# A change to a kernel

A Trainium2 kernel in Tile. Each change is traced through the code before it is run; then its result is given, and at the end why.

## The inputs

From the reference program:

~~~python
D_MODEL = 1024
BATCH = 1
SEQ = 512
DEPTH = 1
HEAD_DIM = 64
N_HEADS_A = 8
N_KV_A = 2
GROUP_A = N_HEADS_A // N_KV_A
N_HEADS_B = 8
WINDOW = 128
WIN_BLOCK = 128
T5_BUCKETS = 32
T5_MAX_DIST = 128
GRID_W = 64
NA_ROWS = 8
NA_COLS = 16
PEER_HEADS = 8
PEER_KEYS = 128
N_EXPERTS = PEER_KEYS * PEER_KEYS
PEER_QDIM = 256
PEER_HALF = PEER_QDIM // 2
PEER_TOPK = 16
PEER_CHUNK = 128
EPS = 1e-6
NEG = -1e30
W_QA = N_HEADS_A * HEAD_DIM
W_KVA = N_KV_A * HEAD_DIM
W_B = N_HEADS_B * HEAD_DIM
D_MIX = W_QA + W_B
D_IN = W_QA + 2 * W_KVA + 3 * W_B
IN_SPLITS = [W_QA, W_QA + W_KVA, W_QA + 2 * W_KVA, W_QA + 2 * W_KVA + W_B, W_QA + 2 * W_KVA + 2 * W_B]
A_Q_HEADS = 8
A_KV_HEADS = 2
A_GROUP = A_Q_HEADS // A_KV_HEADS
B_HEADS = 4
B_V_DIM = 2 * HEAD_DIM
A_Q = A_Q_HEADS * HEAD_DIM
A_KV = A_KV_HEADS * HEAD_DIM
B_QK = B_HEADS * 2 * HEAD_DIM
B_V = B_HEADS * B_V_DIM
MIX_WIDTH = A_Q + B_V
IN_WIDTH = A_Q + 2 * A_KV + 2 * B_QK + B_V
D_FF = 4 * D_MODEL
ROPE_THETA = 10000.0
def setup_inputs(seed=0):
    out = dict(first_inputs(seed))
    for name, value in second_inputs(seed + 1).items():
        if name != "x":
            out[name + "_2"] = value
    return out
def setup_inputs(seed=0):
    import zlib
    import numpy as np
    out = dict(_drawn_inputs(seed))
    spreads = {}
    factors = {'norm1_g': 4.501,
     'sink_a': 8.0,
     'out_norm_a': 4.168,
     'out_norm_b': 4.125,
     'a_q_norm_g_2': 8.0,
     'a_k_norm_g_2': 8.0,
     'b_q_norm_g_2': 5.29,
     'b_k_norm_g_2': 7.051,
     'lambda_q1_2': 5.926,
     'lambda_k1_2': 4.593,
     'lambda_q2_2': 4.564,
     'lambda_k2_2': 8.0}
    for name, (base, spread) in spreads.items():
        noise = np.random.default_rng([zlib.crc32(name.encode()), seed]).standard_normal(out[name].shape)
        drawn = base * np.exp(spread * noise) if base else spread * noise
        out[name] = __import__('jax').numpy.asarray(drawn.astype(out[name].dtype))
    for name, factor in factors.items():
        out[name] = (out[name] * factor).astype(out[name].dtype)
    return out
~~~

## The kernel

This version passes the check below. Parts that the changes do not touch are left out, as marked.

~~~python
from contextlib import ExitStack, contextmanager, nullcontext
import numpy as np
import concourse.bass as bass
import concourse.tile as tile
from concourse import mybir
F32 = mybir.dt.float32
F32R = mybir.dt.float32r
F16 = mybir.dt.float16
U32 = mybir.dt.uint32
I32 = mybir.dt.int32
AF = mybir.ActivationFunctionType
ALU = mybir.AluOpType
AX = mybir.AxisListType
PSUM = bass.MemoryType.PSUM
P = 128
T = 512
D = 1024
KD = 8
EPS = 1e-6
NEG = -1e30
ROWS, COLS = 8, 64
NCH = 128
GRP = 8
NPRE = 44
EARLY = 0
AT = 1
def _groups():
    pre, fresh = [list(range(*r, 2)) for r in ((0, NPRE), (NPRE, NCH))]
    ngrp, out = NCH // GRP, []
    for g in range(ngrp):
        n = 1 if g == 0 else (len(pre) + ngrp - g - 1) // (ngrp - g)
        pairs = [pre.pop(0) for _ in range(n)]
        pairs += [fresh.pop(0) for _ in range(GRP // 2 - n)]
        out.append([c + j for c in pairs for j in range(2)])
    assert not pre and not fresh
    return out
GROUPS = _groups()
RSQRT_SEED = float(0x5F3759DF)
BOFF = [0, 2, 5, 8, 10]
GSC = 2.0 ** 15
BAND = [(0, 2), (0, 3), (1, 4), (2, 4)]
VEC_COLS = {
    "b_ada": (0, 48), "norm1_g": (48, 8), "norm2_g": (56, 8), "final_g": (64, 8),
    "attn_norm_g_2": (72, 8), "mlp_norm_g_2": (80, 8), "out_norm_a": (88, 4),
    "out_norm_b": (92, 4), "sink_a": (96, 8), "b_subln_g_2": (104, 1),
}
NVEC = 105
def build(tc, a, out, stop=None, tap=None):
    nc = tc.nc
    PE, V, S, G = nc.tensor, nc.vector, nc.scalar, nc.gpsimd
# ... lines 51 to 53 left out
    def nm(s):
        cnt[0] += 1
        return f"{s}_{cnt[0]}"
    def taps(name, ap):
        if tap and name in tap:
            st(tap[name], ap)
    def f(ap):
        return ap.bitcast(F32)
    def bc(ap, axis, shape):
        return ap.unsqueeze(axis).broadcast_to(shape)
    with (
        tc.tile_pool(name="const", bufs=1) as cp,
        tc.tile_pool(name="act", bufs=1) as actp,
        tc.tile_pool(name="w", bufs=1) as wp,
        tc.tile_pool(name="ps", bufs=2, space=PSUM) as pp,
        tc.tile_pool(name="dr", bufs=1, space=bass.MemoryType.DRAM) as dp,
    ):
        phase = [None]
        PSB = {"mm": 2, "S": 3, "T": 2, "O": 1}
        def psum(tag="mm"):
            return pp.tile([P, T], F32, name=nm("p" + tag), tag=tag, bufs=PSB[tag])
        TB = {"sq": 2, "nt": 2, "ot": 2, "g": 2, "acc": 2}
        pools = {}
        def scoped(key, **kw):
            es = ExitStack()
            pools[key] = es.enter_context(tc.tile_pool(name=nm(key), **kw))
            return es
        def big(name="g"):
            tag = name if name in TB else "g"
            return pools["tmp"].tile([P, T], F32, name=nm(name), tag=tag, bufs=TB[tag])
        def small(name, n=4):
            return cp.tile([P, n], F32, name=nm(name), tag=f"sm{n}", bufs=4 if n == 16 else 12)
        def tmp(name, shape=(P, T), dt=F32, bufs=2):
            return phase[0].tile(list(shape), dt, name=nm(name), tag=name, bufs=bufs)
        ident = cp.tile([P, P], F32, name="ident")
        ones = cp.tile([P, P], F32, name="ones")
        vec = cp.tile([P, NVEC], F32, name="vec")
        ada = cp.tile([P, 48], F32, name="ada")
        rrs = cp.tile([P, T], F32, name="rrs")
        xt = cp.tile([P, KD, T], F32, name="xt")
        ah = actp.tile([P, KD, T], F32R, name="ah")
        al = actp.tile([P, KD, T], F32R, name="al")
        def vcol(name):
            o, n = VEC_COLS[name]
            return vec[:, o:o + n]
        def rawtile():
            return wp.tile([P, 1024], F32, name=nm("wr"), tag="wr", bufs=3)
        def wtile():
            return wp.tile([P, 1024], F32R, name=nm("w"), tag="w", bufs=6)
        def load_split(src, dst=None):
            raw = rawtile()
            hi, lo = dst or (wtile(), wtile())
            ld(raw, src)
            S.copy(hi, raw)
            G.tensor_tensor(lo, raw, f(hi), op=ALU.subtract)
            return hi, lo
        def mm3(ps, wh, wl, xh, xl, first, last):
            PE.matmul(ps, wh, xh, start=first, stop=False)
            PE.matmul(ps, wh, xl, start=False, stop=False)
            PE.matmul(ps, wl, xh, start=False, stop=last)
        firsts = []
        def start(srcs, ws=None):
            ws = ws or [load_split(s) for s in srcs]
            ps, done = [], []
            def go(order=range(KD), tail=False):
                if not ps:
                    ps.extend(psum(t) for t in ("mm", "mm", "S", "O")[:len(ws)])
                n = len(done)
                last = n + len(order) == KD
                steps = [(k, j) for k in order[:-2 if tail else None] for j in range(len(ws))]
                if tail:
                    steps += [(k, j) for j in range(len(ws)) for k in order[-2:]]
                for k, j in steps:
                    (hi, lo), c = ws[j], slice(k * P, (k + 1) * P)
                    mm3(ps[j], hi[:, c], lo[:, c], ah[:, k], al[:, k],
                        not n and k == order[0], last and k == order[-1])
                done.extend(order)
                if len(done) == KD:
                    firsts.extend(ps)
            return go
        def linear_t(src, tag="mm", queued=True):
            if firsts and queued:
                return firsts.pop(0)
            hi, lo = load_split(src)
            ps = psum(tag)
            for k in range(KD):
                c = slice(k * P, (k + 1) * P)
                mm3(ps, hi[:, c], lo[:, c], ah[:, k], al[:, k], k == 0, k == KD - 1)
            return ps
        def to_rows(ps):
            sb = big("cp")
            S.copy(sb, ps)
            pr = psum("mm")
            for t in range(4):
                PE.transpose(pr[:, t * P:(t + 1) * P], sb[:, t * P:(t + 1) * P], ident)
            return pr
        def rsqrt(y, v, scale, src=None):
            V.tensor_scalar(v, v if src is None else src, scale, EPS, op0=ALU.mult, op1=ALU.add)
            V.tensor_scalar(y.bitcast(I32), v.bitcast(I32), 1, None, op0=ALU.logical_shift_right)
            V.tensor_scalar(y.bitcast(I32), y.bitcast(I32), -1.0, RSQRT_SEED, op0=ALU.mult, op1=ALU.add)
            t = small("nr", max(8, v.shape[1]))[:, :v.shape[1]]
            for _ in range(3):
                V.scalar_tensor_tensor(t, y, -0.5, y, op0=ALU.mult, op1=ALU.mult)
                V.tensor_tensor(t, t, v, op=ALU.mult)
                V.scalar_tensor_tensor(y, t, 1.5, y, op0=ALU.add, op1=ALU.mult)
        class Sums:
            def __init__(self, n, acc=None, tile=None, scale=None, eng=G):
                self.n, self.i, self.acc = n, 0, acc or (lambda: big("acc"))
                self.tile = tile or (lambda: big("sq"))
                self.scale, self.eng = scale, eng
            def add(self, x):
                kw = {} if self.scale is None else {"scale": self.scale[:, self.i:self.i + 1]}
                if self.i == 0:
                    self.acc = self.acc()
                sq = self.acc if self.i == 0 else self.tile()
                S.activation(sq, x, AF.Square, **kw)
                self.i += 1
                if self.i == self.n:
                    self.last = sq
                elif self.i > 1:
                    self.eng.tensor_tensor(self.acc, sq, self.acc, op=ALU.add)
            def columns(self):
                parts = [self.acc] if self.n == 1 else [self.acc, self.last]
                ps = psum("T")
                for t in range(4):
                    for j, p in enumerate(parts):
                        PE.matmul(ps[:, t * P:(t + 1) * P], p[:, t * P:(t + 1) * P], ones,
                                  start=j == 0, stop=j == len(parts) - 1)
                return ps.rearrange("p (t n) -> p t n", t=4)[:, :, 0]
        def spread(y):
            dg = big("dg")
            ps = psum("T")
            for t in range(4):
                c = slice(t * P, (t + 1) * P)
                V.tensor_scalar(dg[:, c], ident, y[:, t:t + 1], None, op0=ALU.mult)
                PE.matmul(ps[:, c], ones, dg[:, c], start=True, stop=True)
            return ps
        def token_rstd(sums, dim):
            v, y = small("v"), small("y")
            rsqrt(y, v, 1.0 / dim, sums.columns())
            return y
        def rstd_of(sums, dim):
            return spread(token_rstd(sums, dim))
        def rstd(tiles, dim):
            sums = Sums(len(tiles))
            for x in tiles:
                sums.add(x)
            return rstd_of(sums, dim)
        def split_to(k, src, bias=None, pool=False):
            if bias is None:
                S.copy(ah[:, k], src)
                (G if pool else V).tensor_tensor(al[:, k], src, f(ah[:, k]), op=ALU.subtract)
            elif pool:
                S.activation(src, src, AF.Identity, bias=bias)
                S.copy(ah[:, k], src)
                G.tensor_tensor(al[:, k], src, f(ah[:, k]), op=ALU.subtract)
            else:
                S.activation(ah[:, k], src, AF.Identity, bias=bias)
                V.scalar_tensor_tensor(al[:, k], src, bias, f(ah[:, k]), op0=ALU.add, op1=ALU.subtract)
        def scaled_to_act(k, gcol):
            if k % 2:
                t = big("nt")
                S.activation(t, xt[:, k], AF.Copy, scale=gcol[:, k:k + 1])
                split_to(k, t, None, True)
            else:
                S.activation(ah[:, k], xt[:, k], AF.Copy, scale=gcol[:, k:k + 1])
                V.scalar_tensor_tensor(al[:, k], xt[:, k], gcol[:, k:k + 1], f(ah[:, k]),
                                       op0=ALU.mult, op1=ALU.subtract)
        def norm_k(k, gcol, rr, shift=None):
            t = big("nt")
            V.scalar_tensor_tensor(t, xt[:, k], gcol[:, k:k + 1], rr, op0=ALU.mult, op1=ALU.mult)
            split_to(k, t, None if shift is None else shift[:, k:k + 1], k % 2 == 1)
        def norm_to_act(gcol, rr, shift=None):
            for k in range(KD):
                norm_k(k, gcol, rr, shift)
        def unperm(ap):
            return ap.rearrange("p (c r) -> p r c", r=ROWS)
        def plain(ap):
            return ap
        def evac_q(pool, ps_rows, view, scale):
            qs = pool.tile([P, T], F32R, name=nm("qs"), tag="qs", bufs=4)
            src = view(ps_rows)
            o = lambda ap: ap.rearrange("p (r c) -> p r c", r=ROWS) if view is unperm else ap
            S.activation(o(qs[0:64]), src, AF.Copy, scale=scale)
            V.scalar_tensor_tensor(o(qs[64:128]), src, scale, o(f(qs[0:64])), op0=ALU.mult, op1=ALU.subtract)
            return qs
        def evac_k(pool, ps_rows, view, tag="ks", bufs=8):
            k1 = pool.tile([P, T], F32R, name=nm("k1"), tag=tag, bufs=bufs)
            k2 = pool.tile([P, T], F32R, name=nm("k2"), tag=tag, bufs=bufs)
            src = view(ps_rows)
            o = lambda ap: ap.rearrange("p (r c) -> p r c", r=ROWS) if view is unperm else ap
            S.copy(o(k1[0:64]), src)
            V.tensor_tensor(o(k1[64:128]), src, o(f(k1[0:64])), op=ALU.subtract)
            S.copy(k2[64:128], f(k1[0:64]))
            V.tensor_copy(k2[0:64], f(k1[64:128]))
            return k1, k2
        def split_v(vst, ps):
            src = ps.rearrange("p (t h d) -> p t h d", t=4, d=64)
            S.copy(vst[:, :, :, 0], src)
            V.tensor_tensor(vst[:, :, :, 1], src, f(vst[:, :, :, 0]), op=ALU.subtract)
        def diag(col):
            d = phase[0].tile([P, P], F32, name=nm("diag"), tag="diag", bufs=4)
            G.tensor_tensor(d, ident, col.broadcast_to([P, P]), op=ALU.mult)
            return d
        def pv_out(po, dst, perm):
            t = big("ot")[0:64]
            S.copy(t, po[64:128])
            i0, i1 = po[0:64], t
            if perm:
                i0 = i0.rearrange("p (r c) -> p r c", r=ROWS)
                i1 = i1.rearrange("p (r c) -> p r c", r=ROWS)
                dst = unperm(dst)
            V.tensor_tensor(dst, i0, i1, op=ALU.add)
        def residual(src, xsrc, gate=None, acc=None, r=None, each=None):
            for n in range(KD):
                x = big("xr")
                ld(x, xsrc[:, n])
                ps = linear_t(src[n])
                if gate is None:
                    V.scalar_tensor_tensor(x, x, vcol("final_g")[:, n:n + 1], r, op0=ALU.mult, op1=ALU.mult)
                    V.tensor_tensor(xt[:, n], ps, x, op=ALU.add)
                else:
                    ins = V.scalar_tensor_tensor(xt[:, n], ps, gate[:, n:n + 1], x, op0=ALU.mult, op1=ALU.add)
                if acc is not None:
                    acc.add(xt[:, n])
                if each is not None:
                    with tc.issue_after(ins.ins):
                        each(n)
        V.memset(ones, 1.0)
        st(ident, a["ident"])
        st(vec, a["vecs"])
        shift1, scale1, gate1 = ada[:, 0:8], ada[:, 8:16], ada[:, 16:24]
        shift2, scale2, gate2 = ada[:, 24:32], ada[:, 32:40], ada[:, 40:48]
        def ada_unit(jt, raw, silu, pool=False):
            ld(raw, a["w_ada"][jt])
            if pool:
                G.tensor_tensor(raw, raw, silu, op=ALU.mult)
                S.activation(raw, raw, AF.Copy, accum_out=ada[:, jt:jt + 1])
            else:
                V.tensor_tensor_reduce(raw, raw, silu, scale=1.0, scalar=0.0, op0=ALU.mult, op1=ALU.add,
                                       accum_out=ada[:, jt:jt + 1])
        def ada_bias(cols):
            V.tensor_tensor(ada[:, cols], ada[:, cols], vcol("b_ada")[:, cols], op=ALU.add)
        tmp_scope = scoped("tmp", bufs=2)
        with tc.tile_pool(name="b1", bufs=1) as bp:
            phase[0] = bp
            ca = bp.tile([P, D], F32, name="ca")
            ld(ca, a["c"])
            S.activation(ca, ca, AF.Silu)
            cd = dp.tile([P, D], F32, name="cd")
            st(cd, ca)
            pt = [[bp.tile([P, 2, 3, 256], F32R, name=f"pt{i}{j}") for j in "hl"] for i in range(2)]
            vsb = bp.tile([P, 4, 8, 2, 64], F32R, name="vsb")
            def spare(n):
                return bp.tile([P, 10 * P], F32, name=nm("ar"), tag=("s", "bb")[n % 2], bufs=2)[:, :D]
# ... lines 309 to 316 left out
            gm = cp.tile([P, 8], F32, name="gm1")
            ws = []
            for k in range(KD):
                for j in range(2):
                    ada_unit(k + 8 * j, spare(j), ca, j == 0 and k % 2 == 1)
                if k < 4:
                    ws.append(load_split(w1[(4, 5, 0, 1)[k]], (wv[:, :1024], wv[:, 1024:2048]) if k == 3 else None))
                ada_bias(slice(k, k + 9, 8))
                V.scalar_tensor_tensor(gm[:, k:k + 1], scale1[:, k:k + 1], 1.0, vcol("norm1_g")[:, k:k + 1],
                                       op0=ALU.add, op1=ALU.mult)
                norm_k(k, gm, rr, shift1)
# ... lines 328 to 336 left out
            def soft(qs, kk, bias, sink):
                mx, den, rd = small("mx"), small("den"), small("rd")
                pss = [psum("S") for _ in range(3)]
                st_ = bp.tile([P, 10 * P], F32, name=nm("s"), tag="s", bufs=2)
# ... lines 341 to 395 left out
            vsa = bp.tile([P, 4, 2, 2, 64], F32R, name="vsa")
            split_v(vsa, vtp)
            def proj_a(i):
                qps = linear_t(w1[i])
                qss = [evac_q(bp, qps[64 * j:64 * j + 64], unperm, 0.125) for j in range(2)]
                return [(0, i, j, qss[j], ks[(2 * i + j) // 4]) for j in range(2)]
            def proj_b(i):
                vtp = to_rows(linear_t(w1[14 + i]))
                split_v(vsb[:, :, 2 * i:2 * i + 2], vtp)
                qps = linear_t(w1[6 + i])
                qss = [evac_q(bp, qps[64 * j:64 * j + 64], plain, 0.125) for j in range(2)]
                kps = linear_t(w1[10 + i])
                kss = [evac_k(bp, kps[64 * j:64 * j + 64], plain) for j in range(2)]
                return [(1, i, j, qss[j], kss[j]) for j in range(2)]
            def front(hd):
                kind, i, j, qs, kk = hd
                h = 2 * i + j
                if kind == 0:
                    bt = bp.tile([P, 3 * P], F32, name=nm("ba"), tag="ba", bufs=2)
                    ld(bt, a["bias_a"][h])
                    return soft(qs, kk, lambda qt: bt[:, (BAND[qt][0] - qt + 1) * P:(BAND[qt][1] - qt + 1) * P],
                                vcol("sink_a")[:, h:h + 1])
                bt = bp.tile([P, 10 * P], F32, name=nm("bb"), tag="bb", bufs=2)
                ld(bt, a["bias_b"][h])
                return soft(qs, kk, lambda qt: bt[:, BOFF[qt] * P:BOFF[qt + 1] * P], None)
            def back(hd, sm):
                kind, i, j, _, _ = hd
                h = 2 * i + j
                vst = (lambda kt: vsb[:, kt, h]) if kind else (lambda kt: vsa[:, kt, h // 4])
                mix(sm, vst, pt[h % 2], o[64 * j:64 * j + 64, 4 * kind + i], kind == 0)
                if j == 1:
                    (acc_a, acc_b)[kind].add(o[:, 4 * kind + i])
                if j == 1:
                    ada_unit(16 + i + 4 * kind, rawtile(), ca)
            def out_norm(acc, g0, gn):
                rr = rstd_of(acc, 512)
                for k in range(4):
                    t = big("nt")
                    V.scalar_tensor_tensor(t, o[:, g0 + k], vcol(gn)[:, k:k + 1], rr, op0=ALU.mult, op1=ALU.mult)
                    split_to(g0 + k, t, None, k % 2 == 1)
# ... lines 436 to 461 left out
            def ada_pair(n):
                for j in range(2):
                    ada_unit(24 + 2 * n + j, spare(j), ca)
# ... lines 465 to 470 left out
        gm = cp.tile([P, 8], F32, name="gm2")
        V.scalar_tensor_tensor(gm, scale2, 1.0, vcol("norm2_g"), op0=ALU.add, op1=ALU.mult)
        go = start([a["w_query"][n] for n in range(3)])
# ... lines 474 to 476 left out
        gd = dp.tile([16, P, NCH * 32], F32, name="gd")
        zd = dp.tile([NPRE, P, T], F32, name="zd")
        z_scope = scoped("z", bufs=1)
        def ztile():
            return pools["z"].tile([P, T], F32, name=nm("z"), tag="z", bufs=3)
        def sumtile():
            return pools["x"].tile([P, T], F32, name=nm("s"), tag="s", bufs=3)
        def xtile():
            return pools["x"].tile([P, 1024], F32R, name=nm("wx"), tag="wx", bufs=5)
        tmats = {}
        def fast_scopes():
            t_scope, x_scope = scoped("t", bufs=1), scoped("x", bufs=1)
            for n in "hl":
                tmats[n] = pools["t"].tile([P, 4, 4, 256], F32R, name=nm("t" + n), tag="t" + n)
            return t_scope, x_scope
        def t_operands(k):
            th, tl = tmats["h"], tmats["l"]
            b1, b2 = sumtile(), sumtile()
            t4 = f(xtile()).rearrange("p (i t) -> p i t", i=4)
            V.tensor_tensor(b1, f(ah[:, k]), f(al[:, k]), op=ALU.add)
            V.tensor_tensor(b2, f(ah[:, k + 4]), f(al[:, k + 4]), op=ALU.add)
            V.tensor_tensor(t4[:, 0], b1[:, 256:], b1[:, :256], op=ALU.subtract)
            V.tensor_tensor(t4[:, 1], b2[:, 256:], t4[:, 0], op=ALU.subtract)
            V.tensor_tensor(t4[:, 2], b2[:, 256:], b1[:, 256:], op=ALU.subtract)
            V.tensor_tensor(t4[:, 3], t4[:, 1], b2[:, :256], op=ALU.subtract)
            S.copy(th[:, k], t4)
            V.tensor_tensor(tl[:, k], t4, f(th[:, k]), op=ALU.subtract)
        def fast_pair(src, c, act, out):
# ... lines 505 to 513 left out
            def product(a, b, ps, w, eng=G):
                wv = w.rearrange("p (i a b) -> p i a b", i=2, a=2)
                hi, lo = wv[:, 0], wv[:, 1]
                S.copy(hi, a)
                eng.tensor_tensor(lo, a, f(hi), op=ALU.subtract)
                for k in range(4):
                    wh, wl = w[:, k * P:(k + 1) * P], w[:, 512 + k * P:512 + (k + 1) * P]
                    PE.matmul(ps, wh, b[0][:, k], start=k == 0, stop=False)
                    PE.matmul(ps, wh, b[1][:, k], start=False, stop=False)
                    PE.matmul(ps, wl, b[0][:, k], start=False, stop=k == 3)
# ... lines 524 to 530 left out
            q = pools["z"].tile([P, 3, 256], F32, name=nm("q"), tag="q", bufs=1)
            u2 = pools["z"].tile([P, 256], F32, name=nm("u2"), tag="u2", bufs=1)
# ... lines 533 to 552 left out
        def plain_z(c, tag="mm"):
            z = ztile()
            S.activation(z, linear_t(a["u"][c], tag, False), AF.Gelu_apprx_tanh)
            return z
        def pre():
            for c in range(NPRE):
                st(zd[c], plain_z(c))
                yield
        pre = pre()
        with tc.tile_pool(name="tk", bufs=1) as kp:
            ee = [kp.tile([P, 4, 8, 16], F32, name=f"ee{i}") for i in range(3)]
            iot = kp.tile([P, P, 2], F16, name="iot")
# ... lines 565 to 567 left out
            io16 = kp.tile([P, 8, 2], F16, name="io16")
            V.tensor_copy(io16, iot[:, 0:16, 0].rearrange("p (a j) -> p a j", j=2))
            SH = (P, 2, 4, 16)
            HK = (P, 8, 16)
            def flat(ap):
                return ap.rearrange("p h t k -> p (h t) k")
            def stage2(pr):
# ... lines 575 to 635 left out
            with tc.tile_pool(name="qy", bufs=1) as yp:
                phase[0] = yp
                vv = yp.tile([P, 2, 8, 4, 16], F32, name="vv")
                ii = yp.tile([P, 2, 8, 4, 16], U32, name="ii")
                def sub_keys():
                    skh, skl = [], []
                    for g in range(2):
                        raw = rawtile()
                        hi = yp.tile([P, 8, P], F32R, name=f"skh{g}")
                        lo = yp.tile([P, 8, P], F32R, name=f"skl{g}")
# ... lines 646 to 653 left out
                for hh in range(16):
# ... lines 655 to 658 left out
                    ytile = lambda n, shape=(P, T), dt=F32, bufs=2: yp.tile(list(shape), dt, name=nm(n), tag=n, bufs=bufs)
# ... lines 660 to 669 left out
                    sc = ytile("sc", (P, 4, P))
# ... lines 671 to 688 left out
            with tc.tile_pool(name="gg", bufs=2) as gp:
                phase[0] = gp
                silu = gp.tile([P, D], F32, name="silu", bufs=1)
                ld(silu, cd)
                for tt in range(4):
# ... lines 694 to 701 left out
                    for sub in range(4):
                        gev = gp.tile([P, P, 32], F32, name=nm("gev"), tag="gev")
                        for q in range(2):
                            t0 = sub * 32 + q * 16
                            sh = [P, 8, P, 2]
                            lt, rh, rl = (gp.tile(sh, F16, name=nm(n), tag=n) for n in ("lt", "rh", "rl"))
# ... lines 708 to 725 left out
                        if sub % 2:
                            ada_unit(40 + 2 * tt + sub // 2, gp.tile([P, D], F32, name=nm("ar"), tag="ar"), silu)
# ... lines 728 to 731 left out
        if stop == "tk":
            with tc.tile_pool(name="dbg", bufs=2) as bp:
                for b in range(16):
                    g = bp.tile([P, NCH * 32], F32, name=nm("g"), tag="g")
# ... lines 736 to 741 left out
        def pinned():
            with tc.issue_after(pin[0].ins) if pin[0] is not None else nullcontext():
                yield
        def second_raw():
            return pools["x"].tile([P, 1024], F32, name=nm("xr"), tag="xr", bufs=2)
        def v_operands(m, b11, b21, pinned=pinned):
# ... lines 748 to 752 left out
            with pinned():
# ... lines 754 to 756 left out
                V.tensor_tensor(t4[:, 3], b2[:, :256], t4[:, 1], op=ALU.subtract)
                S.copy(th, t4)
                ins = V.tensor_tensor(tl, t4, f(th), op=ALU.subtract)
            if pinned is not nullcontext:
                pin[0] = ins
        def fast_prep(n, na, src):
# ... lines 763 to 765 left out
            ld(r1, src[n + 1])
            part = lambda t, s_: t.rearrange("p (m s d) -> p m s d", s=2, d=P)[:, :nf, s_]
            a11, a12, a21, a22 = part(r0, 0), part(r0, 1), part(r1, 0), part(r1, 1)
            sums = []
# ... lines 770 to 779 left out
            def parted(src, w):
                n = src.shape[1]
                S.copy(w[:, :n], src)
                G.tensor_tensor(w[:, n:2 * n], src, f(w[:, :n]), op=ALU.subtract)
                return w, n
# ... lines 785 to 791 left out
        def fast_down(n, ats, gate, w0, w1, sums):
            nf, na = len(vmats), len(ats)
            def raw(ws, i):
                w, n = ws[i >= 2 * nf]
                return [w[:, j * n + (i % (2 * nf)) * P:][:, :P] for j in range(2)]
            swt = lambda w, i, m: [w[:, T * j + (i * nf + m) * P:][:, :P] for j in range(2)]
            lft, rgt = slice(0, 256), slice(256, 512)
            act = lambda i, c: [t[:, c] for t in ats[i]]
            tmat = lambda i, m: [t[:, i - 1] for t in vmats[m]]
            def product(ps, w, x, plain=None, half=None):
                rest = range(2 * nf, na) if plain else ()
                for i in rest:
                    mm3(ps, *raw(plain, i), *act(i, half), i == 2 * nf, w is None and i == na - 1)
                for m in range(nf if w else 0):
                    mm3(ps, *w(m), *x(m), not rest and m == 0, m == nf - 1)
            p16 = psum("T")
            product(p16[:, lft], lambda m: raw(w0, 2 * m), lambda m: act(2 * m, lft))
            p23 = psum("S")
            product(p23[:, lft], lambda m: raw(w0, 2 * m + 1), lambda m: act(2 * m + 1, lft), w0, lft)
            product(p23[:, rgt], lambda m: swt(sums[1], 1, m), lambda m: act(2 * m + 1, rgt), w0, rgt)
            product(p16[:, rgt], lambda m: swt(sums[0], 1, m), lambda m: tmat(2, m))
            q = pools["z"].tile([P, 3, 256], F32, name=nm("q"), tag="q", bufs=1)
            u2 = pools["z"].tile([P, 256], F32, name=nm("u2"), tag="u2", bufs=1)
            S.copy(q[:, 0], p16[:, lft])
            V.tensor_tensor(u2, q[:, 0], p16[:, rgt], op=ALU.add)
            p57 = psum("S")
            product(p57[:, lft], lambda m: swt(sums[0], 0, m), lambda m: tmat(1, m))
            product(p57[:, rgt], lambda m: swt(sums[1], 0, m), lambda m: tmat(3, m))
            pin[0] = V.tensor_tensor(q[:, 1:3], p57.rearrange("p (i t) -> p i t", i=2), bc(u2, 1, [P, 2, 256]), op=ALU.add)
            z0 = q[:, 0:2].rearrange("p i t -> p (i t)")
            V.tensor_tensor(z0, z0, p23, op=ALU.add)
            p4 = psum("T")
            product(p4[:, lft], lambda m: raw(w1, 2 * m + 1), lambda m: tmat(4, m), w1, lft)
            product(p4[:, rgt], None, None, w1, rgt)
            z1 = ztile()
# ... lines 827 to 831 left out
        def add_out(n, ps, gate):
            if gate is None:
                V.tensor_tensor(xt[:, n], ps, xt[:, n], op=ALU.add)
            else:
                V.scalar_tensor_tensor(xt[:, n], ps, gate[:, n:n + 1], xt[:, n], op0=ALU.mult, op1=ALU.add)
        def down(ats, src, gate, done=None):
            na = len(ats)
            half = 3 * na // 4
            def run(ps, w, cs):
                for c in cs:
                    q = slice(c * P, (c + 1) * P)
                    mm3(ps, w[0][:, q], w[1][:, q], *ats[c], c == 0, c == na - 1)
            for n in range(KD):
                if n == 0:
# ... lines 846 to 851 left out
                    for cs in (range(half), range(half, na)):
                        for ps, w in zip(pss, ws):
                            run(ps, w, cs)
                if 2 <= n < (KD if done is None else KD - 2) and vmats:
                    if n % 2 == 0:
                        fast_down(n, ats, gate, *(prep if n == 2 else fast_prep(n, na, src)))
                else:
                    if n < 2:
                        ps = pss[n]
                    else:
                        w, ps = load_split(src[n]), psum()
                        run(ps, w, range(na))
                    add_out(n, ps, gate)
                if done is not None:
                    done(n)
        xd = dp.tile([P, KD, T], F32, name="xd")
        def final_sums(n):
            st(xd[:, n], xt[:, n])
            acc1.add(xt[:, n])
            acc2.add(xt[:, n])
        t_scope, x_scope = fast_scopes()
        def acc_tile():
            return f(xtile())[:, :T]
        acc1, acc2 = [Sums(KD, acc_tile, ztile, s, V) for s in (None, vcol("final_g"))]
        with tc.tile_pool(name="pe", bufs=1) as ep:
            phase[0] = ep
            def gate_tile():
                return second_raw().rearrange("p (b j t) -> p b j t", b=16, j=2)
            def gate_pair(c):
                gt = gate_tile()
                ld(gt.rearrange("p b e t -> p b (e t)"), gd[:, :, c * 32:(c + 2) * 32].rearrange("b p w -> p b w"))
                return gt
            def gated(z, gt, j):
                r3 = lambda ap: ap.rearrange("p (b t) -> p b t", t=32)
                V.tensor_tensor(r3(z), r3(z), gt[:, :, j], op=ALU.mult)
                xh, xl = [ep.tile([P, T], F32R, name=nm("a" + s), tag="a" + s, bufs=GRP) for s in "hl"]
                S.copy(xh, z)
                pin[0] = V.tensor_tensor(xl, z, f(xh), op=ALU.subtract)
                return xh, xl
            def early(n):
                if 1 <= n <= 4:
                    t_operands(n - 1)
            tv = ep.tile([P, 2, 4, 256], F32R, name="tv")
            for gi, chunks in enumerate(GROUPS):
# ... lines 896 to 900 left out
                for c in order:
                    gt = gate_pair(c)
                    def use(cc, z, gt=gt):
                        ats[cc] = gated(z, gt, cc % 2)
# ... lines 905 to 909 left out
                    elif gi == 0:
                        for j in range(2):
                            use(c + j, plain_z(c + j, "S"))
                    else:
                        fast_pair(a["u"], c, lambda z: S.activation(z, z, AF.Gelu_apprx_tanh), use)
                    if vmats and EARLY and c == order[AT]:
                        v_operands(0, ats[chunks[0]], ats[chunks[1]], nullcontext)
                after = early if gi == 0 else final_sums if gi == len(GROUPS) - 1 else None
                down([ats[c] for c in chunks], a["v"][gi], gate2, after)
        vmats.clear()
        pin[0] = None
        taps("x1p", xt)
        taps("ada", ada)
        if stop == "peer":
            return
        c1, c2 = acc1.columns(), acc2.columns()
        x_scope.close()
        t_scope.close()
        z_scope.close()
        TB["acc"] = 1
        tmp_scope = scoped("tmp", bufs=2)
        v1, v2, y1, y2 = small("v"), small("v"), small("y"), small("y")
        rsqrt(y1, v1, 1.0 / D, c1)
        V.tensor_tensor(v2, c2, y1, op=ALU.mult)
        V.tensor_tensor(v2, v2, y1, op=ALU.mult)
        rsqrt(y2, v2, 1.0 / D)
        y12 = small("y")
        V.tensor_tensor(y12, y1, y2, op=ALU.mult)
        r12 = spread(y12)
        g12 = cp.tile([P, 8], F32, name="g12")
        V.tensor_tensor(g12, vcol("final_g"), vcol("attn_norm_g_2"), op=ALU.mult)
        w2 = a["w_in_2"]
        go = start([w2[4], w2[5], w2[0]])
        norm_to_act(g12, r12)
        go()
        S.copy(rrs, spread(y1))
        with tc.tile_pool(name="b2", bufs=1) as bp:
            phase[0] = bp
            o = xt
            rowv = bp.tile([P, 8, 64], F32, name="rowv")
            ld(rowv, a["rowv"])
            lam = small("lam")
            gk = bp.tile([P, 64], F32, name="gk")
            V.tensor_tensor(gk, rowv[:, 2], rowv[:, 3], op=ALU.mult)
            sg = bp.tile([P, 1], F32, name="sg")
            V.tensor_scalar(sg, vcol("b_subln_g_2"), 1.0 - (0.8 - 0.6), None, op0=ALU.mult)
            PTB = 3
            VB0 = 2
            def pt_tiles():
                return [bp.tile([P, 4, 256], F32R, name=nm("pt" + s), tag="pt" + s, bufs=PTB) for s in "hl"]
            def stile():
                return bp.tile([P, T], F32, name=nm("s"), tag="s", bufs=6)
            def row_sums(ps, ss):
                row = qp.tile([P, T], F32, name=nm("row"), tag="row", bufs=3)
                S.copy(row, ps)
                sq = big("sq")
                S.activation(sq, ps, AF.Square)
                V.tensor_reduce(ss, sq.rearrange("p (g d) -> p g d", d=64), axis=AX.X, op=ALU.add)
                return row
            def normed(row, rs, tab=None, gmul=None):
                d3 = row.rearrange("p (g d) -> p g d", d=64)
                V.tensor_tensor(d3, d3, bc(rs, 2, [P, 8, 64]), op=ALU.mult)
                r4 = row.rearrange("p (t h d) -> p t h d", t=4, d=64)
                if gmul is not None:
                    V.tensor_tensor(d3, d3, bc(gmul, 1, [P, 8, 64]), op=ALU.mult)
                if tab is not None:
                    gc, gs = tab
                    rot = big("rot")
                    o4 = rot.rearrange("p (t h d) -> p t h d", t=4, d=64)
                    for b_ in range(2):
                        for s_ in range(2):
                            co, ci = 32 * b_ + 16 * s_, 32 * b_ + 16 * (1 - s_)
                            V.tensor_tensor(o4[:, :, :, co:co + 16], r4[:, :, :, ci:ci + 16],
                                            bc(gs[:, :, b_, s_], 2, [P, 4, 2, 16]), op=ALU.mult)
                    V.tensor_tensor(r4, r4, bc(gc, 2, [P, 4, 2, 64]), op=ALU.mult)
                    G.tensor_tensor(row, row, rot, op=ALU.add)
            def to_cols(row):
                pc = psum("T")
                for t in range(4):
                    PE.transpose(pc[:, t * P:(t + 1) * P], row[:, t * P:(t + 1) * P], ident)
                return pc
            def put_t(pst, pts, qt):
                hi = pts[0][:, :, (qt % 2) * P:(qt % 2 + 1) * P]
                lo = pts[1][:, :, (qt % 2) * P:(qt % 2 + 1) * P]
                src = pst.rearrange("p (j q) -> p j q", q=P)
                S.copy(hi, src)
                V.tensor_tensor(lo, src, f(hi), op=ALU.subtract)
            with tc.tile_pool(name="qk2", bufs=1) as qp:
                rope = big("rope").rearrange("p (a t d) -> p a t d", a=2, t=4)
                st(rope, a["rope"])
                tabs = []
                for gi in range(2):
                    gc = qp.tile([P, 4, 64], F32, name=f"gc{gi}")
                    gs = qp.tile([P, 4, 2, 2, 16], F32, name=f"gs{gi}")
                    V.tensor_tensor(gc, rope[:, 0], bc(rowv[:, gi], 1, [P, 4, 64]), op=ALU.mult)
                    g5 = rowv[:, gi].rearrange("p (b s w) -> p b s w", b=2, s=2)
                    r5 = rope[:, 1].rearrange("p t (b s w) -> p t b s w", b=2, s=2)
                    for s_ in range(2):
                        V.tensor_tensor(gs[:, :, :, s_], r5[:, :, :, s_], bc(g5[:, :, 1 - s_], 1, [P, 4, 2, 16]), op=ALU.mult)
                    tabs.append((gc, gs))
                lj = qp.tile([P, 2, 64], F32, name="lj")
                V.tensor_tensor(lj, rowv[:, 4:8:2], rowv[:, 5:8:2], op=ALU.mult)
                V.tensor_reduce(lam[:, 0:2], lj, axis=AX.X, op=ALU.add)
                S.activation(lam[:, 0:2], lam[:, 0:2], AF.Exp)
                V.tensor_tensor(lam[:, 2:3], lam[:, 0:1], lam[:, 1:2], op=ALU.subtract)
                V.tensor_scalar(lam[:, 2:3], lam[:, 2:3], 0.8 - 0.6, -1.0, op0=ALU.add, op1=ALU.mult)
                def one_row(src, tab):
                    ss, rs = small("ss", 8), small("rs", 8)
                    row = row_sums(to_rows(linear_t(src)), ss)
                    rsqrt(rs, ss, 1.0 / 64)
                    normed(row, rs, tab)
                    return row
                krow = one_row(w2[4], tabs[1])
                vsa = qp.tile([P, 4, 2, 2, 64], F32R, name="vsa2")
                split_v(vsa, to_rows(linear_t(w2[5])))
                vbh = qp.tile([P, 4, T], F32R, name="vbh")
                vbl = qp.tile([P, 4, T], F32R, name="vbl")
                ksa = []
                def pa(i):
                    qrow = one_row(w2[i], tabs[0])
                    yield
                    if i == 0:
                        kcp = to_cols(krow)
                        ksa.extend(evac_k(qp, kcp[64 * j:64 * j + 64], plain, "ksa", 4) for j in range(2))
                    qcp = to_cols(qrow)
                    yield [(0, 2 * i + j, evac_q(qp, qcp[64 * j:64 * j + 64], plain, 0.125), ksa[i // 2])
                           for j in range(2)]
                def vb(h):
                    vp = to_rows(linear_t(w2[14 + h])).rearrange("p (t d) -> p t d", t=4)
                    c = slice(h * P, (h + 1) * P)
                    S.copy(vbh[:, :, c], vp)
                    V.tensor_tensor(vbl[:, :, c], vp, f(vbh[:, :, c]), op=ALU.subtract)
                def pb(h):
                    if h >= VB0:
                        vb(h)
                    ss, rs = small("ss", 16), small("rs", 16)
                    qrow = row_sums(to_rows(linear_t(w2[6 + h])), ss[:, 0:8])
                    krow = row_sums(to_rows(linear_t(w2[10 + h])), ss[:, 8:16])
                    rsqrt(rs, ss, 1.0 / 64)
                    normed(qrow, rs[:, 0:8])
                    normed(krow, rs[:, 8:16], None, gk)
                    yield
                    qcp = to_cols(qrow)
                    qss = [evac_q(qp, qcp[64 * j:64 * j + 64], plain, 0.125) for j in range(2)]
                    kcp = to_cols(krow)
                    kss = [evac_k(qp, kcp[64 * j:64 * j + 64], plain, "ks", 6) for j in range(2)]
                    yield [(1, h, qss, kss)]
                def half_front(hd, hf):
                    kind, h, qs, kk = hd
                    res = []
                    for qt in (2 * hf, 2 * hf + 1):
                        mx, den = small("mx"), small("den")
                        qc = slice(qt * P, (qt + 1) * P)
                        if kind == 0:
# ... lines 1064 to 1066 left out
                            s = stile()
                            V.tensor_reduce(mx[:, 0:1], ps, axis=AX.X, op=ALU.max, negate=True)
                            S.activation(s, ps, AF.Exp, bias=mx[:, 0:1], accum_out=den[:, 0:1])
                            V.reciprocal(den[:, 2:3], den[:, 0:1])
                            S.activation(s, s, AF.Copy, scale=den[:, 2:3])
                            res.append(s)
                        else:
                            bt = qp.tile([P, T], F32, name=nm("bd"), tag="bd", bufs=2)
                            ld(bt, a["bias_d"][h][:, qt])
                            ss = []
                            for j in range(2):
                                ps = psum("S")
# ... lines 1079 to 1081 left out
                                V.tensor_tensor_reduce(s, ps, bt, scale=1.0, scalar=-3e38, op0=ALU.add, op1=ALU.max,
                                                       accum_out=mx[:, j:j + 1])
                                ss.append(s)
                            V.tensor_scalar(mx[:, 0:2], mx[:, 0:2], -1.0, None, op0=ALU.mult)
                            for j in range(2):
                                S.activation(ss[j], ss[j], AF.Exp, bias=mx[:, j:j + 1], accum_out=den[:, j:j + 1])
                            V.reciprocal(den[:, 2:4], den[:, 0:2])
                            V.tensor_tensor(den[:, 3:4], den[:, 3:4], lam[:, 2:3], op=ALU.mult)
                            S.activation(ss[0], ss[0], AF.Copy, scale=den[:, 2:3])
                            V.scalar_tensor_tensor(ss[0], ss[1], den[:, 3:4], ss[0], op0=ALU.mult, op1=ALU.add)
                            res.append(ss[0])
                    return res
                def half_back(hd, hf, res, po):
# ... lines 1095 to 1103 left out
                    for kt in range(4):
                        if kind == 0:
                            vst = vsa[:, kt, h // 4]
                            PE.matmul(pc, vst, pts[0][:, kt], start=kt == 0, stop=False)
                            PE.matmul(pc, vst, pts[1][:, kt], start=False, stop=kt == 3)
                        else:
                            c = slice(h * P, (h + 1) * P)
                            mm3(pc, vbh[:, kt, c], vbl[:, kt, c], pts[0][:, kt], pts[1][:, kt], kt == 0, kt == 3)
                def finish(hd, po):
                    kind, h, _, _ = hd
                    if kind == 0:
                        pv_out(po, o[64 * (h % 2):64 * (h % 2) + 64, h // 2], False)
                    else:
                        ov = big("ot")
                        S.copy(ov, po)
                        rr = rstd([ov], P)
                        V.scalar_tensor_tensor(o[:, 4 + h], ov, sg[:, 0:1], rr, op0=ALU.mult, op1=ALU.mult)
# ... lines 1121 to 1128 left out
                def do_back(hd, hf, res):
                    if hf == 0:
                        pos[id(hd)] = psum("O")
                    po = pos[id(hd)]
                    half_back(hd, hf, res, po)
                    if hf == 1:
                        finish(hd, po)
                for pi in range(8):
                    cur = nxt
                    steps = [(hd, hf) for hd in cur for hf in range(2)]
                    for si, (hd, hf) in enumerate(steps):
                        res = half_front(hd, hf)
                        if si == 0 and pi + 1 < 8:
                            next(gens[pi + 1])
                        if pi == 7:
                            ks = ((0, 1), (2, 4), (5,), (6,))[si]
                            if si == 0:
                                go = start([a["w_out_2"][n] for n in range(2)])
                            for k in ks:
                                split_to(k, o[:, k], None, k % 2 == 1)
                            go(ks)
                        if prev is not None:
                            do_back(*prev)
                        prev = (hd, hf, res)
# ... lines 1153 to 1156 left out
            for k in (7, 3):
                split_to(k, o[:, k])
            go((7, 3))
            acc = Sums(KD)
            residual(a["w_out_2"], xd, None, acc, rrs)
        taps("x3", xt)
        go = start([a["w_up"][n] for n in range(3)])
        for k in range(KD):
            scaled_to_act(k, vcol("mlp_norm_g_2"))
        y = token_rstd(acc, D)
        go(range(6))
        S.copy(rrs, spread(y))
        go((6, 7), True)
        tmp_scope.close()
        t_scope, x_scope = fast_scopes()
        z_scope = scoped("z", bufs=1)
        def relu2(z, src=None):
            V.scalar_tensor_tensor(z, z if src is None else src, 0.0, rrs, op0=ALU.max, op1=ALU.mult)
            S.activation(z, z, AF.Square)
        with tc.tile_pool(name="ml", bufs=1) as ep:
            def hidden(c, z):
                xh, xl = [ep.tile([P, T], F32R, name=nm("u" + s), tag="u" + s, bufs=GRP) for s in "hl"]
                S.copy(xh, z)
                pin[0] = V.tensor_tensor(xl, z, f(xh), op=ALU.subtract)
                ats.append((xh, xl))
            tv = ep.tile([P, 2, 4, 256], F32R, name="tv")
# ... lines 1183 to 1207 left out
    def unit_t(w):
        k, n = w.shape
        return c(w.reshape(k // P, P, n // P, P).transpose(2, 1, 0, 3).reshape(n // P, P, k))
# ... lines 1211 to 1237 left out
    def bucket(rel):
        n = np.abs(rel)
        large = 8 + sum((n >= th).astype(np.int64) for th in (12, 16, 23, 32, 46, 64, 91))
        return np.where(rel > 0, 16, 0) + np.where(n < 8, n, large)
# ... lines 1242 to 1258 left out
    bd = np.asarray(i["rel_bias_2"])[bucket(rel)].transpose(2, 0, 1)
# ... lines 1260 to 1268 left out
def kernel(**inputs):
# ... lines 1270 to 1273 left out
    aps = {k: nc.dram_tensor(f"in_{k}_dram", v.shape, mybir.dt.from_np(v.dtype), kind="ExternalInput").ap()
           for k, v in arrays.items()}
    out = nc.dram_tensor("out_0_dram", (P, KD, T), F32, kind="ExternalOutput").ap()
# ... lines 1277 to 1285 left out
~~~

## The check

Each version is built for the chip and then run in the instruction-level simulator with its race detector on. The run must end, and the outputs must be finite and agree with the reference within bounds. A version can fail by a data race, a semaphore race, a deadlock, NaN or inf, wrong values, a read of memory that it has not written, or a refusal by the build. The simulator fills memory that was never written with NaN and refuses most reads of bytes that still belong to an earlier tile. Tile gives a tile its slot at its first write; tiles of one tag take their slots in the order in which the code first writes them, while other ready work may be reordered; a deadlock over slots is found when the kernel is built.

## Change 1, to the kernel above

~~~diff
--- before.py
+++ after.py
@@ -140,9 +140,12 @@
                 c = slice(k * P, (k + 1) * P)
                 mm3(ps, hi[:, c], lo[:, c], ah[:, k], al[:, k], k == 0, k == KD - 1)
             return ps
-        def to_rows(ps):
+        def to_rows(ps, factor=None):
             sb = big("cp")
-            S.copy(sb, ps)
+            if factor is None:
+                S.copy(sb, ps)
+            else:
+                V.tensor_tensor(sb, ps, factor, op=ALU.mult)
             pr = psum("mm")
             for t in range(4):
                 PE.transpose(pr[:, t * P:(t + 1) * P], sb[:, t * P:(t + 1) * P], ident)
@@ -210,9 +213,9 @@
             else:
                 S.activation(ah[:, k], src, AF.Identity, bias=bias)
                 V.scalar_tensor_tensor(al[:, k], src, bias, f(ah[:, k]), op0=ALU.add, op1=ALU.subtract)
-        def scaled_to_act(k, gcol):
-            if k % 2:
-                t = big("nt")
+        def scaled_to_act(k, gcol, pool=True):
+            if k % 2 and pool:
+                t = big("sc")
                 S.activation(t, xt[:, k], AF.Copy, scale=gcol[:, k:k + 1])
                 split_to(k, t, None, True)
             else:
@@ -865,10 +868,14 @@
                 if done is not None:
                     done(n)
         xd = dp.tile([P, KD, T], F32, name="xd")
+        g12 = cp.tile([P, 8], F32, name="g12")
+        V.tensor_tensor(g12, vcol("final_g"), vcol("attn_norm_g_2"), op=ALU.mult)
         def final_sums(n):
             st(xd[:, n], xt[:, n])
             acc1.add(xt[:, n])
             acc2.add(xt[:, n])
+            for k in {5: (4, 5, 0, 1, 2, 3), 6: (6,), 7: (7,)}.get(n, ()):
+                scaled_to_act(k, g12, False)
         t_scope, x_scope = fast_scopes()
         def acc_tile():
             return f(xtile())[:, :T]
@@ -922,7 +929,11 @@
         taps("ada", ada)
         if stop == "peer":
             return
+        w2 = a["w_in_2"]
+        go = start([w2[4], w2[5], w2[0]])
+        go((4, 5, 0, 1, 2, 3))
         c1, c2 = acc1.columns(), acc2.columns()
+        go((6, 7))
         x_scope.close()
         t_scope.close()
         z_scope.close()
@@ -933,16 +944,12 @@
         V.tensor_tensor(v2, c2, y1, op=ALU.mult)
         V.tensor_tensor(v2, v2, y1, op=ALU.mult)
         rsqrt(y2, v2, 1.0 / D)
+        r12, q12 = [cp.tile([P, 16], F32, name=n) for n in ("r12", "q12")]
         y12 = small("y")
         V.tensor_tensor(y12, y1, y2, op=ALU.mult)
-        r12 = spread(y12)
-        g12 = cp.tile([P, 8], F32, name="g12")
-        V.tensor_tensor(g12, vcol("final_g"), vcol("attn_norm_g_2"), op=ALU.mult)
-        w2 = a["w_in_2"]
-        go = start([w2[4], w2[5], w2[0]])
-        norm_to_act(g12, r12)
-        go()
-        S.copy(rrs, spread(y1))
+        each = lambda ap: ap.rearrange("p (a t h) -> p a t h", a=2, t=4)
+        V.tensor_copy(each(r12), y12.unsqueeze(1).unsqueeze(3).broadcast_to([P, 2, 4, 2]))
+        V.tensor_tensor(q12, r12, r12, op=ALU.mult)
         with tc.tile_pool(name="b2", bufs=1) as bp:
             phase[0] = bp
             o = xt
@@ -955,6 +962,14 @@
             V.tensor_scalar(sg, vcol("b_subln_g_2"), 1.0 - (0.8 - 0.6), None, op0=ALU.mult)
             PTB = 3
             VB0 = 2
+            r12s = bp.tile([P, T], F32, name="r12s")
+            S.copy(r12s, spread(y12))
+            S.copy(rrs, spread(y1))
+            def head_rstd(rs, ss):
+                n = ss.shape[1]
+                V.tensor_tensor(ss, ss, q12[:, :n], op=ALU.mult)
+                rsqrt(rs, ss, 1.0 / 64)
+                V.tensor_tensor(rs, rs, r12[:, :n], op=ALU.mult)
             def pt_tiles():
                 return [bp.tile([P, 4, 256], F32R, name=nm("pt" + s), tag="pt" + s, bufs=PTB) for s in "hl"]
             def stile():
@@ -1016,12 +1031,12 @@
                 def one_row(src, tab):
                     ss, rs = small("ss", 8), small("rs", 8)
                     row = row_sums(to_rows(linear_t(src)), ss)
-                    rsqrt(rs, ss, 1.0 / 64)
+                    head_rstd(rs, ss)
                     normed(row, rs, tab)
                     return row
                 krow = one_row(w2[4], tabs[1])
                 vsa = qp.tile([P, 4, 2, 2, 64], F32R, name="vsa2")
-                split_v(vsa, to_rows(linear_t(w2[5])))
+                split_v(vsa, to_rows(linear_t(w2[5]), r12s))
                 vbh = qp.tile([P, 4, T], F32R, name="vbh")
                 vbl = qp.tile([P, 4, T], F32R, name="vbl")
                 ksa = []
@@ -1035,7 +1050,7 @@
                     yield [(0, 2 * i + j, evac_q(qp, qcp[64 * j:64 * j + 64], plain, 0.125), ksa[i // 2])
                            for j in range(2)]
                 def vb(h):
-                    vp = to_rows(linear_t(w2[14 + h])).rearrange("p (t d) -> p t d", t=4)
+                    vp = to_rows(linear_t(w2[14 + h]), r12s).rearrange("p (t d) -> p t d", t=4)
                     c = slice(h * P, (h + 1) * P)
                     S.copy(vbh[:, :, c], vp)
                     V.tensor_tensor(vbl[:, :, c], vp, f(vbh[:, :, c]), op=ALU.subtract)
@@ -1045,7 +1060,7 @@
                     ss, rs = small("ss", 16), small("rs", 16)
                     qrow = row_sums(to_rows(linear_t(w2[6 + h])), ss[:, 0:8])
                     krow = row_sums(to_rows(linear_t(w2[10 + h])), ss[:, 8:16])
-                    rsqrt(rs, ss, 1.0 / 64)
+                    head_rstd(rs, ss)
                     normed(qrow, rs[:, 0:8])
                     normed(krow, rs[:, 8:16], None, gk)
                     yield
~~~

### Trace

1. The diff, hunk by hunk.
 - `to_rows(ps, factor=None)`: with a factor, the copy into `sb` (tag `g`) becomes a VectorE multiply of PSUM `ps` by SBUF `factor`.
 - `scaled_to_act(k, gcol, pool=True)`: new flag; the odd-k temporary moves from tag `nt` to `big("sc")`, which falls to tag `g`.
 - `g12` moves up. `final_sums` writes `ah`/`al` at n = 5, 6, 7.
 - After the expert phase: `start`, `go` over six k, the two `columns()` (PSUM `T`), `go((6, 7))`, then the scope closes.
 - New `r12`, `q12` [P, 16] in `cp`; `norm_to_act` is removed.
 - New `r12s` [P, 512] in `b2`; the write of `rrs` moves; `head_rstd` is added.
 - `one_row`, `split_v`, `vb` and `pb` use `head_rstd` or `r12s`.

2. Is `xt[:, k]` final when it is scaled? With `done` set and `vmats` non-empty, `2 <= n < KD - 2` sends n = 2..5 to the fast branch, with `fast_down` at n = 2 and n = 4; part of that function is left out. `add_out(n, ps, gate)` handles n = 0, 1, 6, 7 and comes before `done(n)`. `fast_prep` reads `src[n + 1]`, so one call serves two rows. At `done(5)` rows 0..5 have been written, at `done(6)` row 6, at `done(7)` row 7. The dict `{5: (4, 5, 0, 1, 2, 3), 6: (6,), 7: (7,)}` names each k once and only after its row.

3. Does anyone still need the old `ah` at that point? The last group is neither `gi == 0` nor followed by another, so its `u` products precede `down`. In the expert phase `t_operands` reads `ah` only under `early` (group 0). The printed `fast_down` reads `ats`, `vmats`, weights and sums. Matmuls of the last group that read `ah` come earlier in the code, and Tile turns the overwrite into a tracked write-after-read. The next readers are the `go` matmuls, behind the new writes.

4. Can `scaled_to_act` run there, with `tmp` not yet reopened? `if k % 2 and pool` is false with `pool=False`, so no `big()` is called. The else branch is `S.activation(ah[:, k], xt[:, k], AF.Copy, scale=gcol[:, k:k + 1])`, then `V.scalar_tensor_tensor` forming xt·g − hi. Both work SBUF to SBUF with a [P, 1] scalar. `g12` is written before `final_sums` is even defined.

5. PSUM flags and slots. `go((4,5,0,1,2,3))`: `done` is empty, so n = 0; the start flag falls at k = 4; `last` is 6 == 8, false, so nothing stops. `go((6,7))`: n = 6, `last` true, stop at k = 7, no second start. `ps` takes `mm`, `mm`, `S`. Between the calls `columns()` takes both `T` slots, which are other banks, so its start flags cannot clear bits of the open groups; the Trainium skill's PSUM page limits that clearing to the bank holding the output. `go((6,7))` requests no new tile. The next `T` request is `spread(y12)`, after c1 and c2 have been read on VectorE. No slot cycle forms.
 SBUF weight slots: three `load_split` calls take all six `w` slots, whose earlier holders in `down` end with its n = 7 run.

6. `firsts` afterwards. Tiles pop as w2[4], w2[5], w2[0], matching `one_row(w2[4])`, `linear_t(w2[5])` and `pa(0)`. For w2[4], `S.copy(sb, ps)` releases one `mm` before `pr` takes it. For w2[5], `V.tensor_tensor(sb, ps, factor)` is the last reader of that slot. VectorE takes one PSUM and one SBUF input here, within the one-PSUM-input limit on that same page.

7. The arithmetic. The projections now lack r12 per token.
 - V: `ps` is [feature, token]; `spread(y12)` puts y12 of every token on all partitions along the free axis. Multiplying before the transpose is correct for w2[5] and w2[14+h].
 - Q and K: rows have token t·128+p on partition p and groups ordered (t h). `each(r12)` splits 16 as a=2, t=4, h=2; y12 becomes [P,1,4,1] broadcast to [P,2,4,2]. Column 8a+2t+h holds y12[p,t]. In `pb`, 0:8 is q and 8:16 is k; `one_row` uses `[:, :8]`.
 - `head_rstd`: ss·r12², then rsqrt(·/64+EPS), then ·r12. This equals the old normalisation of r12-scaled rows, EPS included.
 All calls w2[0..3], 4, 5, 6+h, 10+h and 14+h pass through one of the two forms.

8. Small tiles. `head_rstd` adds no tile; `ss` is scaled in place. `y1` and `y12` now live until the spreads in `b2`; between y12 and its spread no other `sm4` tile is written, since `lam` is first written after both spreads. Twelve slots suffice. `r12` and `q12` carry distinct names and are both written before `one_row`. `r12s` is filled by `S.copy(r12s, spread(y12))` before any `to_rows` with a factor; `rrs` before `residual`.

9. Does `r12s` fit? Bytes per partition:
 - `cp`: 20,096 for the large tiles, 1,024 for smalls, 96 for gm1/gm2/g12, 128 new: 21,344.
 - `act` 32,768; `wp` 12,288 + 24,576.
 - `tmp` with `nt`: sq, nt, ot, g at 2 each and acc 1 is 18,432.
 - `b2`: 2,048 + 256 + 32 + 24,576 + 12,288 + new 2,048 = 41,248.
 - `qk2`: 4,096 + 512 + 6,144 + 4,096 + 16,384 + 8,192 + 8,192 + 12,288 + 4,096 = 64,000.
 The sum is 214,656, against about 212,992 (the Trainium skill's SBUF page gives ≈208 KiB usable). That is over by 1,664.

10. Correction to step 9: is `nt` still in this `tmp` pool? Its users were `norm_k` through `norm_to_act`, now removed here, and `scaled_to_act`, now `sc` on tag `g`. `out_norm` belongs to the first scope; `finish` uses `ot`. With `nt` gone, 4,096 bytes go, giving 210,560, which is 2,432 under. The old version was 212,480, also under, so the count agrees with passing code. In the other phases growth is only 128 bytes of `cp`.

11. Tag `g` with two slots: in the MLP start, `big("sc")` is written by ScalarE, read by `split_to`, then free; four odd k rotate. `token_rstd` uses no `g`, and `dg` of `spread(y)` comes after. In `b2`, both `dg` tiles precede `rope`, as their readers do. No holder waits on a later one.

12. Weighing. No data hazard, slot cycle, unwritten read or wrong factor was found. The riskiest new access is overwriting `ah` inside the last `down`, closed by the dict's n = 5, 6, 7 order and by every printed `ah` reader coming earlier. The tightest point is space, closed by `big("sc")` removing `nt`. The forecast is a pass.

Verdict before the run: it passes the check (chance of passing: 87 in 100).

### Result

The version passed the check.

## Why change 1 passed

A near version deadlocked:

~~~text
DeadlockException: Deadlock detected!
Tile bd_3681_21981 (needed by I-21982, InstDMACopy from kernel.py::1090) is waiting for a slot of tag 'bd' of pool 'qk2' (bufs=2); all of that tag's slots are held by bd_3650_21844, bd_3657_21865.
Tile nr_3600_21663 (needed by I-21664, InstTensorScalarPtr from kernel.py::159) is waiting for a slot of tag 'sm16' of pool 'const' (bufs=4); all of that tag's slots are held by q12_3528_21298, r12_3527_21297, rs_3583_21572, ss_3582_21571.
Tile row_3717_22121 (needed by I-22122, InstTensorCopy from kernel.py::979) is waiting for a slot of tag 'row' of pool 'qk2' (bufs=3); all of that tag's slots are held by row_3590_21611, row_3598_21654, row_3670_21924.
[cut]
~~~

From that version to this one:

~~~diff
--- before.py
+++ after.py
@@ -945,5 +945,5 @@
         V.tensor_tensor(v2, v2, y1, op=ALU.mult)
         rsqrt(y2, v2, 1.0 / D)
-        r12, q12 = small("r12", 16), small("q12", 16)
+        r12, q12 = [cp.tile([P, 16], F32, name=n) for n in ("r12", "q12")]
         y12 = small("y")
         V.tensor_tensor(y12, y1, y2, op=ALU.mult)
~~~

The place that could break is tag `sm16`, which has four slots: `bufs=4 if n == 16 else 12`. In `pb`, `small("ss", 16)` and `small("rs", 16)` take two. `rsqrt` inside `head_rstd` takes a third for `small("nr", max(8, v.shape[1]))`, since `ss` there is 16 wide.

`r12` and `q12` are read by `head_rstd` in every later `pb`, so they must stay live until its last call. The passing line gives them slots of their own: `[cp.tile([P, 16], F32, name=n) for n in ("r12", "q12")]`. Then a `pb` needs three of the four `sm16` slots.

The near version wrote `small("r12", 16), small("q12", 16)`. Its message names `nr_3600_21663` waiting while all `sm16` slots are held by `q12_3528_21298`, `r12_3527_21297`, `rs_3583_21572` and `ss_3582_21571`. `ss` and `rs` cannot be released until `rsqrt` and `normed` have run, `rsqrt` needs `nr`, and `r12` and `q12` are still to be read. The waits on `bd` and `row` are likely consequences.

The deciding rule, from the code and the message, is that tiles of one tag share its `bufs` slots, and a long-lived tile keeps its slot until its last reader.

The trace in hindsight. The forecast was right. Step 9's overrun is corrected by step 10, and the byte sums recount. The decisive point lies in step 8, which says "`r12` and `q12` carry distinct names" and that `head_rstd` "adds no tile". It counts twelve `sm4` slots but not the four `sm16` slots, nor the `nr` tile that `rsqrt` requests, so the riskiest place was closed without its count.

Steps 2 and 3 rested partly on left-out lines of `fast_down`, and step 2 on unseen lines that fill `vmats`. The pass settles the space total, and for the simulator the overwrite of `ah`; behaviour on a chip is not run.

To carry over. When a change adds tiles that stay live through a phase, count the slots of their tag against every tile the phase needs at once, including scratch tiles requested inside helpers such as `rsqrt`.
